# A change to a kernel

A Trainium2 kernel in Tile. Each change is traced through the code before it is run; then its result is given, and at the end why.

## The inputs

From the reference program:

~~~python
D_MODEL = 1024
BATCH = 1
SEQ = 128
DEPTH = 2
DEC_BATCH = 1
DEC_SEQ = 1024
PAST_LEN = 128
GRID_W = 64
N_EVEN = (DEPTH + 1) // 2
N_ODD = DEPTH // 2
CONV_CH = D_MODEL // 2
FOURIER_CH = D_MODEL - CONV_CH
FOURIER_GROUPS = 4
FOURIER_GROUP_CH = FOURIER_CH // FOURIER_GROUPS
SSM_GROUP_CH = 16
SSM_GROUPS = D_MODEL // SSM_GROUP_CH
SSM_STATE = 64
D_FF = ((8 * D_MODEL + 3 * 256 - 1) // (3 * 256)) * 256
N_MOD = 6
RMS_EPS = 1e-6
LAMBDA_RE_MAX = -1e-4
kernel_name = 'bidir_conv_fourier_s5_prefix_dit'
_drawn_inputs = setup_inputs
def setup_inputs(seed: int = 0) -> dict:
    key = jax.random.key(seed)
    ks = jax.random.split(key, 24)
    f32 = jnp.float32
    def nrm(k, shape, s):
        return s * jax.random.normal(k, shape, f32)
    G, P, Hg = SSM_GROUPS, SSM_STATE, SSM_GROUP_CH
    lam_shape = (N_ODD, 2, G, P)
    return {
        'x_prompt': nrm(ks[0], (BATCH, SEQ, D_MODEL), 1.0),
        'x_sample': nrm(ks[1], (DEC_BATCH, DEC_SEQ, D_MODEL), 1.0),
        'state_ssm': nrm(ks[2], (DEC_BATCH, N_ODD, 2, G, P, 2), 0.5),
        'c': nrm(ks[3], (DEC_BATCH, D_MODEL), 1.0),
        'c_ctx': nrm(ks[4], (D_MODEL,), 1.0),
        'w_ada': nrm(ks[5], (DEPTH, D_MODEL, N_MOD * D_MODEL), 0.5 * D_MODEL ** -0.5),
        'b_ada': nrm(ks[6], (DEPTH, N_MOD * D_MODEL), 0.02),
        'norm1_g': 1.0 + nrm(ks[7], (DEPTH, D_MODEL), 0.02),
        'norm2_g': 1.0 + nrm(ks[8], (DEPTH, D_MODEL), 0.02),
        'final_g': 1.0 + nrm(ks[9], (D_MODEL,), 0.02),
        'w_in_mix': nrm(ks[10], (N_EVEN, D_MODEL, 3 * CONV_CH + FOURIER_CH), D_MODEL ** -0.5),
        'w_conv': nrm(ks[11], (N_EVEN, 3, CONV_CH), 3 ** -0.5),
        'w_out_mix': nrm(ks[12], (N_EVEN, CONV_CH + FOURIER_CH, D_MODEL), (CONV_CH + FOURIER_CH) ** -0.5),
        'ssm_lambda_re': -0.5 + nrm(ks[13], lam_shape, 0.01),
        'ssm_lambda_im': math.pi * jnp.arange(P, dtype=f32) + nrm(ks[14], lam_shape, 0.01),
        'ssm_log_step': jax.random.uniform(ks[15], (N_ODD, 2, G), f32, math.log(1e-3), math.log(1e-1)),
        'ssm_b_re': nrm(ks[16], (N_ODD, 2, G, P, Hg), (2 * Hg) ** -0.5),
        'ssm_b_im': nrm(ks[17], (N_ODD, 2, G, P, Hg), (2 * Hg) ** -0.5),
        'ssm_c_re': nrm(ks[18], (N_ODD, 2, G, Hg, P), (2 * P) ** -0.5),
        'ssm_c_im': nrm(ks[19], (N_ODD, 2, G, Hg, P), (2 * P) ** -0.5),
        'ssm_d': nrm(ks[20], (N_ODD, D_MODEL), 1.0),
        'w_glu': nrm(ks[21], (N_ODD, D_MODEL, 2 * D_MODEL), D_MODEL ** -0.5),
        'w_ffn_in': nrm(ks[22], (DEPTH, D_MODEL, 2 * D_FF), D_MODEL ** -0.5),
        'w_ffn_out': nrm(ks[23], (DEPTH, D_FF, D_MODEL), D_FF ** -0.5),
    }
def setup_inputs(seed=0):
    import zlib
    import numpy as np
    out = dict(_drawn_inputs(seed))
    spreads = {}
    factors = {'norm1_g': 2.916,
     'norm2_g': 7.542,
     'final_g': 8.098,
     'ssm_lambda_re': 20.704,
     'ssm_c_re': 21.6,
     'state_ssm': 8.0,
     'ssm_c_im': 8.0}
    for name, (base, spread) in spreads.items():
        noise = np.random.default_rng([zlib.crc32(name.encode()), seed]).standard_normal(out[name].shape)
        drawn = base * np.exp(spread * noise) if base else spread * noise
        out[name] = __import__('jax').numpy.asarray(drawn.astype(out[name].dtype))
    for name, factor in factors.items():
        out[name] = (out[name] * factor).astype(out[name].dtype)
    return out
~~~

## The kernel

This version passes the check below. Parts that the changes do not touch are left out, as marked.

~~~python
import math
from contextlib import ExitStack
import numpy as np
import concourse.bass as bass
import concourse.tile as tile
from concourse import mybir
from concourse.masks import make_identity
from concourse._compat import with_exitstack
F32 = mybir.dt.float32
F32R = mybir.dt.float32r
I32 = mybir.dt.int32
AF = mybir.ActivationFunctionType
OP = mybir.AluOpType
PSUM = bass.MemoryType.PSUM
DRAM = bass.MemoryType.DRAM
D = 1024
NF = D // 128
LAT = 1024
CTX = 128
TOK = LAT + CTX
CW = 384
NCH = TOK // CW
DFF = 2816
NH = DFF // 128
GRID = 64
EPS = 1e-6
T8 = 8
NC_LAT = LAT // T8
NC_CTX = CTX // T8
UW = NC_CTX + 1 + NC_LAT
W = UW + 1
LX = NC_CTX + 1
SLOT = 8 * W
def segs(ch):
    lo, hi = ch * CW, (ch + 1) * CW
    out = []
    if lo < LAT:
        out.append((lo, min(hi, LAT), 0))
    if hi > LAT:
        out.append((max(lo, LAT), hi, 1))
    return out
@with_exitstack
# ... lines 43 to 49 left out
):
    nc = tc.nc
    V, S, G, PE = nc.vector, nc.scalar, nc.gpsimd, nc.tensor
    uid = [0]
    def nm(p):
        uid[0] += 1
        return f"{p}{uid[0]}"
    const = ctx.enter_context(tc.tile_pool(name="const", bufs=1))
    dram = ctx.enter_context(tc.tile_pool(name="dram", bufs=1, space=DRAM))
    psp = ctx.enter_context(tc.tile_pool(name="psp", bufs=1, space=PSUM))
    wp = ctx.enter_context(tc.tile_pool(name="wp", bufs=2))
    xp = ctx.enter_context(tc.tile_pool(name="xp", bufs=8))
    sqp = ctx.enter_context(tc.tile_pool(name="sqp", bufs=3))
    rqp = ctx.enter_context(tc.tile_pool(name="rqp", bufs=16))
    def bank(p="mm"):
        return psp.tile([128, 512], F32, tag="mm", name=nm(p), bufs=6)
    def aux(p="ax"):
        return psp.tile([128, 512], F32, tag="ax", name=nm(p), bufs=2)
    def xtile(p="x"):
        return xp.tile([128, TOK], F32, tag="x", name=nm(p))
    ident = const.tile([128, 128], F32, name="ident")
    make_identity(nc, ident)
    ones = const.tile([128, 1], F32, name="ones")
    V.memset(ones, 1.0)
    vec_a = const.tile([128, 96], F32, name="vec_a")
    vec_b = const.tile([128, 64], F32, name="vec_b")
    modt = [const.tile([128, 48, 2], F32, name=f"modt{l}") for l in range(2)]
    scale_t = [const.tile([128, 4, 8, 2], F32, name=f"scalet{l}") for l in range(2)]
    cond = const.tile([128, 8, 32], F32, name="cond")
    sel = const.tile([128, 2], F32, name="sel")
    N1, N2, FG, WC = 0, 16, 32, 40
    NVB = 52
    def load_w(src, k0, nk, c0, ncol):
        raw = wp.tile([128, 1024], F32, tag="wraw", name=nm("wraw"))
        r3 = raw[:, :nk * ncol].rearrange("p (k c) -> p k c", k=nk)
        nc.sync.dma_start(r3, src[k0 * 128:(k0 + nk) * 128, c0:c0 + ncol].rearrange("(k p) c -> p k c", p=128))
        hi = wp.tile([128, 1024], F32R, tag="whi", name=nm("whi"))
        lo = wp.tile([128, 1024], F32R, tag="wlo", name=nm("wlo"))
        n = nk * ncol
        S.activation(hi[:, :n], raw[:, :n], AF.Copy)
        V.tensor_sub(lo[:, :n], raw[:, :n], hi[:, :n].bitcast(F32))
        return (hi[:, :n].rearrange("p (k c) -> p k c", k=nk), lo[:, :n].rearrange("p (k c) -> p k c", k=nk))
    def mm3(ps, w, wk, wc, xs, start, stop):
        wh = w[0][:, wk, wc:wc + 128]
        wl = w[1][:, wk, wc:wc + 128]
        PE.matmul(ps, wh, xs[0], start=start, stop=False)
        PE.matmul(ps, wh, xs[1], start=False, stop=False)
        PE.matmul(ps, wl, xs[0], start=False, stop=stop)
    def gemm_tile(w, wc, h, ch):
        ps = bank()
        for k in range(NF):
            mm3(ps[:, :CW], w, k, wc, h[k][ch], k == 0, k == NF - 1)
        return ps[:, :CW]
    class Pools:
        def __init__(self, hp, act, tmp, nt=4, na=24, ns=0):
            self.hp, self.act, self.tmp, self.nt, self.na, self.ns = hp, act, tmp, nt, na, ns
        def a(self, p, dt=F32):
            return self.act.tile([128, CW], dt, tag="a", name=nm(p), bufs=self.na)
        def h(self, p, dt=F32):
            return self.hp.tile([128, CW], dt, tag="h", name=nm(p), bufs=48)
        def s(self, p, dt=F32):
            return self.act.tile([128, CW], dt, tag="s", name=nm(p), bufs=self.ns) if self.ns else self.a(p, dt)
        def t(self, p):
            return self.tmp.tile([128, CW], F32, tag="tmp", name=nm(p), bufs=self.nt)
        def pair(self, p, src, lo_eng=None, alloc=None):
            alloc = alloc or self.h
            hi, lo = alloc(p + "h", F32R), alloc(p + "l", F32R)
            S.activation(hi, src, AF.Copy)
            (lo_eng or V).tensor_sub(lo, src, hi.bitcast(F32))
            return hi, lo
    def rsqrt(v, n):
        i1 = rqp.tile([128, 12], I32, tag="rq", name=nm("rq"))
        i2 = rqp.tile([128, 12], I32, tag="rq", name=nm("rq"))
        a = rqp.tile([128, 12], F32, tag="rq", name=nm("rq"))
        V.tensor_scalar(i1[:, :n], v.bitcast(I32), 1, None, op0=OP.arith_shift_right)
        V.tensor_scalar(i2[:, :n], i1[:, :n], -1.0, 1597463007.0, op0=OP.mult, op1=OP.add)
        y = i2[:, :n].bitcast(F32)
        for _ in range(3):
            V.tensor_mul(a[:, :n], y, y)
            V.scalar_tensor_tensor(a[:, :n], a[:, :n], -0.5, v, op0=OP.mult, op1=OP.mult)
            V.scalar_tensor_tensor(y, a[:, :n], 1.5, y, op0=OP.add, op1=OP.mult)
        return y
    class Norm:
        def __init__(self, P):
            self.P, self.r, self.sq = P, {}, {}
            self.ssq = [sqp.tile([128, CW], F32, tag="ssq", name=nm("ssq")) for _ in range(NCH)]
        def add(self, xt, f, ch):
            lo, hi = ch * CW, (ch + 1) * CW
            if f == 0:
                S.activation(self.ssq[ch], xt[:, lo:hi], AF.Square)
                return
            sq = self.P.s("sq")
            S.activation(sq, xt[:, lo:hi], AF.Square)
            if f < NF - 1:
                G.tensor_add(self.ssq[ch], self.ssq[ch], sq)
            else:
                self.sq[ch] = sq
        def finish(self, ch):
            ps = aux("nst")
            sq = self.sq.pop(ch)
            for j in range(3):
                for part in (self.ssq[ch], sq):
                    PE.matmul(ps[:, j:j + 1], part[:, j * 128:(j + 1) * 128], ones, start=part is not sq, stop=part is sq)
            v = rqp.tile([128, 12], F32, tag="rq", name=nm("v"))
            V.tensor_scalar(v[:, :3], ps[:, :3], 1.0 / D, EPS, op0=OP.mult, op1=OP.add)
            self.r[ch] = rsqrt(v[:, :3], 3)
        def scale(self, ch):
            return spread(self.r[ch])
    def spread(r):
        rb = aux("nrb")
        for j in range(3):
            PE.transpose(rb[:, j * 128:(j + 1) * 128], r[:, j:j + 1].to_broadcast([128, 128]), ident)
        return rb
    def modulated(P, rb, ch, xs, l, which, h):
        sc = scale_t[l]
        lo, hi = ch * CW, (ch + 1) * CW
        for f in range(NF):
            t = P.t("t")
            V.tensor_mul(t, xs[f][:, lo:hi], rb[:, :CW])
            for a, b, s in segs(ch):
                S.activation(t[:, a - lo:b - lo], t[:, a - lo:b - lo], AF.Identity,
                             scale=sc[:, which, f, s:s + 1], bias=modt[l][:, 24 * which + f, s:s + 1])
            h[f][ch] = P.pair("h", t, G if f % 2 else V)
    def newh():
        return [[None] * NCH for _ in range(NF)]
    def vectors(P):
        ra = P.t("ra")[:, :128]
        nc.scalar.dma_start(ra[:96], b_ada.rearrange("l (r p) -> (l r) p", p=128))
        pa = aux()
        PE.transpose(pa[:, :96], ra[:96], ident[:96, :96])
        V.tensor_copy(vec_a, pa[:, :96])
        rb = P.t("rb")[:, :128]
        nc.scalar.dma_start(rb[0:8], c.rearrange("o (r p) -> (o r) p", p=128))
        nc.scalar.dma_start(rb[8:16], c_ctx.rearrange("(r p) -> r p", p=128))
        nc.scalar.dma_start(rb[16:32], norm1_g.rearrange("l (r p) -> (l r) p", p=128))
        nc.scalar.dma_start(rb[32:48], norm2_g.rearrange("l (r p) -> (l r) p", p=128))
        nc.scalar.dma_start(rb[48:56], final_g.rearrange("(r p) -> r p", p=128))
        nc.scalar.dma_start(rb[56:68], w_conv.rearrange("o t (r p) -> (o t r) p", p=128))
        pb = aux()
        PE.transpose(pb[:, :68], rb[:68], ident[:68, :68])
        V.tensor_copy(vec_b[:, :NVB], pb[:, 16:68])
        V.memset(cond, 0.0)
        S.activation(cond[:, :, 0:2], pb[:, :16].rearrange("p (s k) -> p k s", s=2), AF.Silu)
        V.memset(sel, 0.0)
        for j in range(4):
            V.tensor_copy(sel[32 * j:32 * j + 2, :], ident[32 * j:32 * j + 2, 32 * j:32 * j + 2])
    def ada_slice(P, l, s, eng=None):
        ps = aux("ada")
        for k in range(8):
            raw = P.s("araw")
            (eng or nc.sync).dma_start(raw, w_ada[l, k * 128:(k + 1) * 128, s * CW:(s + 1) * CW])
            j = k % 4
            PE.matmul(ps[32 * j:32 * j + 32, :CW], cond[:, k, :], raw, start=(k < 4), stop=(k >= 4))
        row = P.t("arow")
        S.activation(row, ps[:, :CW], AF.Copy)
        po = aux("adat")
        for i in range(3):
            PE.matmul(po[:, 2 * i:2 * i + 2], row[:, 128 * i:128 * i + 128], sel, start=True, stop=True)
        V.tensor_add(modt[l][:, 3 * s:3 * s + 3, :], po[:, :6].rearrange("p (i s) -> p i s", s=2),
                     vec_a[:, 48 * l + 3 * s:48 * l + 3 * s + 3, None].to_broadcast([128, 3, 2]))
    def ada_load(pool, l, s):
        raw = pool.tile([128, 8, 128], F32, tag="araw", name=nm("araw"), bufs=1)
        nc.scalar.dma_start(raw, w_ada[l, :, s * 128:s * 128 + 128].rearrange("(k p) c -> p k c", p=128))
        return raw
    def ada_block(P, l, s, raw):
        ps = aux("ada")
        for k in range(8):
            j = k % 4
            PE.matmul(ps[32 * j:32 * j + 32, :128], cond[:, k, :], raw[:, k, :], start=(k < 4), stop=(k >= 4))
        row = P.t("arow")[:, :128]
        S.activation(row, ps[:, :128], AF.Copy)
        po = aux("adat")
        PE.matmul(po[:, 0:2], row, sel, start=True, stop=True)
        V.tensor_scalar(modt[l][:, s, :], po[:, 0:2], vec_a[:, 48 * l + s:48 * l + s + 1], None, op0=OP.add)
    def ada_scale(l, which):
        V.tensor_scalar(scale_t[l][:, which], modt[l][:, 24 * which + 8:24 * which + 16, :], 1.0, None, op0=OP.add)
        g0 = (N1 if which == 0 else N2) + 8 * l
        V.tensor_mul(scale_t[l][:, which], scale_t[l][:, which],
                     vec_b[:, g0:g0 + 8, None].to_broadcast([128, 8, 2]))
    def gate(l, which, f, s):
        return modt[l][:, 24 * which + 16 + f, s:s + 1]
    sgn_col = const.tile([128, 1], F32, name="sgn_col")
    nc.scalar.dma_start(sgn_col, dft_edge)
    def mixer(P, big, x, h, norm2, hn):
        def bslot(p):
            return big.tile([128, TOK], F32, tag="b", name=nm(p))
        small = P.tmp.tile([128, 256], F32, tag="dsm", name="dsm", bufs=1)
        nc.scalar.dma_start(small, dft_small)
        z = []
        zps = P.tmp.tile([128, 512], F32, tag="zps", name="zps", bufs=1)
        zed = P.tmp.tile([128, 4, 2], F32, tag="zed", name="zed", bufs=1)
        s_l = 1.0 / math.sqrt(LAT * 128)
        def four_in(i):
            w = load_w(w_in_mix[0], 0, NF, 1536 + i * 128, 128)
            ft = bslot("f")
            for ch in range(NCH):
                S.activation(ft[:, ch * CW:(ch + 1) * CW], gemm_tile(w, 0, h, ch), AF.Copy)
            fo = bslot("ff")
            V.tensor_add(fo[:, 1:512], ft[:, 1:512], ft[:, 1023:512:-1])
            V.tensor_copy(fo[:, 0:513:512], ft[:, 0:513:512])
            V.memset(fo[:, 513:514], 0.0)
            V.tensor_sub(fo[:, 514:1025], ft[:, 1:512], ft[:, 1023:512:-1])
            return ft, fo
        def channel_dft(i, ft, fo):
            zt = [P.a("z") for _ in range(3)]
            for g in range(3):
                ps = aux("cd")
                for j in range(3):
                    q = 3 * g + j
                    src = ft[:, LAT:TOK] if q == 8 else fo[:, q * 128 + (q >= 4):q * 128 + 128 + (q >= 4)]
                    PE.matmul(ps[:, j * 128:(j + 1) * 128], src, small[:, 128:256] if 4 <= q < 8 else small[:, 0:128],
                              start=True, stop=True)
                S.activation(zt[g], ps[:, :CW], AF.Copy)
            ps = aux("cd")
            PE.matmul(ps[:, :128], ft[:, LAT:TOK], small[:, 128:256], start=True, stop=True)
            PE.matmul(ps[:, 128:129], small[:, :128], fo[:, 512:513], start=True, stop=True)
            S.activation(zps[:, i * 128:(i + 1) * 128], ps[:, :128], AF.Copy, scale=-1.0)
            S.activation(zed[:, i, 0:1], ps[:, 128:129], AF.Copy, scale=s_l)
            S.activation(zed[:, i, 1:2], ps[:, 128:129], AF.Copy, scale=-s_l)
            z.append([zt[q // 3][:, (q % 3) * 128:(q % 3 + 1) * 128] for q in range(9)])
        def conv_part(i):
            wg = load_w(w_in_mix[0], 0, NF, i * 128, 128)
            wv = load_w(w_in_mix[0], 0, NF, 1024 + i * 128, 128)
            qs = []
            for ch in range(NCH):
# ... lines 275 to 279 left out
                for a, b, s in segs(ch):
# ... lines 281 to 285 left out
                    V.scalar_tensor_tensor(qv[:, :, :wd - 1], pv[:, :, 1:], vec_b[:, WC + 8 + i:WC + 9 + i],
                                           qv[:, :, :wd - 1], op0=OP.mult, op1=OP.add)
                qs.append(q)
            wo = load_w(w_in_mix[0], 0, NF, 512 + i * 128, 128)
            for ch in range(NCH):
# ... lines 291 to 301 left out
        for i in range(1, 4):
            ada_slice(P, 0, 8 + 2 * i, nc.scalar)
            cv.append(conv_part(i))
            ada_slice(P, 0, 9 + 2 * i, nc.scalar)
        ada_scale(0, 1)
        dc = [bslot("dc") for _ in range(4)]
        for half in range(2):
            for m, src in enumerate((dft_cos, dft_sin)):
                nc.scalar.dma_start(dc[2 * m + half][:, :1024].rearrange("p (k c) -> p k c", k=2),
                                    src[half * 256:(half + 1) * 256].rearrange("(k p) c -> p k c", p=128))
# ... lines 312 to 334 left out
        for ch in range(NCH):
            for o in range(NF):
                w = load_w(w_out_mix[0], 0, NF, o * 128, 128)
                update(x, o, ch, gemm_tile(w, 0, y, ch), 0, 0)
                norm2.add(x[o], o, ch)
                if ch and o == 0:
                    norm2.finish(ch - 1)
                if ch and o == 1:
                    modulated(P, norm2.scale(ch - 1), ch - 1, x, 0, 1, hn)
        norm2.finish(NCH - 1)
        modulated(P, norm2.scale(NCH - 1), NCH - 1, x, 0, 1, hn)
    def update(x, o, ch, ps, l, which):
        for a, b, s in segs(ch):
            V.scalar_tensor_tensor(x[o][:, a:b], ps[:, a - ch * CW:b - ch * CW], gate(l, which, o, s),
                                   x[o][:, a:b], op0=OP.mult, op1=OP.add)
    def ffn(P, l, x, h, norm_next, steps=None, nsteps=0, at_end=None, per_chunk=None):
        hid = {}
        done = [0.0, 0.0]
        def pump(work):
            done[0] += work
            while steps is not None and done[1] < nsteps * min(1.0, done[0] / (NH * NCH * 2 * 24 + NH * NF * NCH * 3)):
                done[1] += 1
                next(steps, None)
        def inner(j):
            wg = load_w(w_ffn_in[l], 0, NF, j * 128, 128)
            wu = load_w(w_ffn_in[l], 0, NF, DFF + j * 128, 128)
            hid[j] = []
            for ch in range(NCH):
                sg = P.t("sg")
                S.activation(sg, gemm_tile(wg, 0, h, ch), AF.Silu)
                pump(24)
                V.tensor_mul(sg, sg, gemm_tile(wu, 0, h, ch))
                hid[j].append(P.pair("hid", sg, alloc=P.a))
                pump(24)
        def outer(j0, last):
# ... lines 370 to 372 left out
            for o, ch in order:
# ... lines 374 to 377 left out
                if last:
                    norm_next.add(x[o], o, ch)
                    if ch and o == 2:
                        norm_next.finish(ch - 1)
                    if ch and o == 4 and per_chunk:
                        per_chunk(ch - 1)
                    if ch == NCH - 1 and o == NF - 1:
                        norm_next.finish(ch)
                pump(6)
            hid.pop(j0), hid.pop(j0 + 1)
        for j in range(NH):
            inner(j)
            if j >= 2 and j % 2 == 0:
                outer(j - 2, False)
        if steps is not None:
# ... lines 393 to 397 left out
    rho = const.tile([128, 64], F32, name="rho")
    e_d = dram.tile([8, 2, 128, 1024], F32, name="e_d")
    f_d = dram.tile([8, 2, 128, 1024], F32, name="f_d")
    t_d = dram.tile([8, 2, 128, 8 * W], F32, name="t_d")
    m_d = dram.tile([8, 16, T8, 8, 128], F32, name="m_d")
    u_d = dram.tile([8, 128, T8, UW], F32, name="u_d")
    yd_d = dram.tile([8, 128, T8, UW], F32, name="yd_d")
    x_d = dram.tile([8, 128, TOK], F32, name="x_d")
    def exp_poly(P, x, n):
        def t(p, dt=F32):
            return P.s(p, dt)[:, :n]
# ... lines 409 to 412 left out
        V.tensor_scalar(k, k, -12582912.0, None, op0=OP.add)
        yield
        V.scalar_tensor_tensor(r, k, -0.693359375, xc, op0=OP.mult, op1=OP.add)
        V.scalar_tensor_tensor(r, k, 2.12194440e-4, r, op0=OP.mult, op1=OP.add)
        cs = [1.0 / math.factorial(i) for i in range(8)]
        V.tensor_scalar(p, r, cs[7], None, op0=OP.mult)
        for i in range(6, 0, -1):
            V.scalar_tensor_tensor(p, p, cs[i], r, op0=OP.add, op1=OP.mult)
            if i % 3 == 1:
                yield
        V.tensor_scalar(k, k, 127.0, 8388608.0, op0=OP.add, op1=OP.mult)
        V.tensor_copy(ki, k)
        V.scalar_tensor_tensor(p, p, 1.0, ki.bitcast(F32), op0=OP.add, op1=OP.mult)
        return p
    def sincos(P, a, n):
        def t(p):
            return P.s(p)[:, :n]
# ... lines 430 to 433 left out
        for bits in (8, 8, 8):
            e = math.floor(math.log2(rest))
            q = 2.0 ** (e - bits + 1)
            parts.append(math.floor(rest / q) * q)
            rest -= parts[-1]
        parts.append(rest)
        V.tensor_scalar(k, a, 1.0 / two_pi, 12582912.0, op0=OP.mult, op1=OP.add)
        V.tensor_scalar(k, k, -12582912.0, None, op0=OP.add)
        V.scalar_tensor_tensor(r, k, -parts[0], a, op0=OP.mult, op1=OP.add)
        yield
        for q in parts[1:]:
            V.scalar_tensor_tensor(r, k, -q, r, op0=OP.mult, op1=OP.add)
        yield
        V.tensor_mul(z, r, r)
        c_s = [(-1.0) ** i / math.factorial(2 * i + 1) for i in range(9)]
        c_c = [(-1.0) ** i / math.factorial(2 * i) for i in range(10)]
        V.tensor_scalar(sn, z, c_s[8], None, op0=OP.mult)
        for i in range(7, 0, -1):
            V.scalar_tensor_tensor(sn, sn, c_s[i], z, op0=OP.add, op1=OP.mult)
            if i % 3 == 1:
                yield
        V.scalar_tensor_tensor(sn, sn, 1.0, r, op0=OP.add, op1=OP.mult)
        V.tensor_scalar(cn, z, c_c[9], None, op0=OP.mult)
        for i in range(8, 0, -1):
            V.scalar_tensor_tensor(cn, cn, c_c[i], z, op0=OP.add, op1=OP.mult)
            if i % 3 == 1:
                yield
        V.tensor_scalar(cn, cn, 1.0, None, op0=OP.add)
        return sn, cn
    def state_layout(dst0, dst1, dup):
        ps = aux("sl")
        PE.transpose(ps[:, :128], dup, ident)
        V.tensor_copy(dst0, ps[0:64, 0:64])
        V.tensor_copy(dst1, ps[64:128, 64:128])
    class Tables:
        def __init__(self, pool):
            def t(n, k):
                return pool.tile([128, k, 64], F32, name=n, bufs=1)
            self.pf = [t("pf0", 10), t("pf1", 10)]
            self.pe = [t("pe0", 8), t("pe1", 8)]
            self.t2 = [t("t20", 8), t("t21", 8)]
            self.w = [t("w0", 1), t("w1", 1)]
        def build(self, P, pool):
            def sm(p, k=1):
                return pool.tile([128, k, 64], F32, tag=p, name=nm(p), bufs=1)
            lam = []
            for i, src in enumerate((ssm_lambda_re, ssm_lambda_im)):
                dup = pool.tile([128, 128], F32, tag="dup", name=nm("dup"), bufs=2)
# ... lines 482 to 484 left out
                state_layout(lm[0:64, 0, :], lm[64:128, 0, :], dup)
                lam.append(lm)
            st = sm("st")
            for d in range(2):
                nc.scalar.dma_start(st[64 * d:64 * d + 64, 0, :],
                                    ssm_log_step[0, d:d + 1, :].to_broadcast([64, 64]))
            yield
            step = yield from exp_poly(P, st[:, 0, :], 64)
            V.tensor_scalar(lam[0], lam[0], -1e-4, None, op0=OP.min)
            ang, a4 = sm("ang", 11), sm("a4", 4)
# ... lines 495 to 498 left out
            for m in range(1, 4):
                V.tensor_scalar(a4[:, m, :], a4[:, 0, :], float(2 ** m), None, op0=OP.mult)
            yield
            pw = [sm("pw0", 9), sm("pw1", 9)]
            mag = (yield from exp_poly(P, a4.rearrange("p k g -> p (k g)"), 256)).rearrange("p (k g) -> p k g", g=64)
            V.tensor_copy(rho, mag[:, 3, :])
            V.memset(pw[0][:, 0, :], 1.0)
            V.memset(pw[1][:, 0, :], 0.0)
            yield
            for r0, r1 in ((0, 4), (4, 8), (8, 11)):
                n = (r1 - r0) * 64
                sn, cn = yield from sincos(P, ang[:, r0:r1, :].rearrange("p k g -> p (k g)"), n)
                for m in range(r0, r1):
                    s1 = sn[:, (m - r0) * 64:(m - r0 + 1) * 64]
# ... lines 513 to 516 left out
                    if m >= 3:
                        V.tensor_copy(self.t2[0][:, m - 3, :], c1)
                        V.tensor_copy(self.t2[1][:, m - 3, :], s1)
                yield
            tm = sm("tm")
            for e, i, j in ((3, 2, 1), (5, 4, 1), (6, 4, 2), (7, 4, 3)):
# ... lines 523 to 527 left out
                V.tensor_add(pw[1][:, e, :], pw[1][:, e, :], tm[:, 0, :])
                yield
            for i in range(2):
                V.memset(self.pf[i][0:64, 9, :], 0.0)
# ... lines 532 to 550 left out
            V.tensor_mul(self.w[1], self.w[1], dn)
            yield
    def cmul(dst, a, b, c, d, tmp, op):
        V.tensor_mul(dst, a, b)
        V.tensor_mul(tmp, c, d)
        V.tensor_tensor(dst, dst, tmp, op=op)
    def table_steps(P, pool, tb):
        dcol = pool.tile([64, 32], F32, name="dcol", bufs=1)
        idb = pool.tile([64, 16], F32, name="idb", bufs=1)
# ... lines 560 to 563 left out
        def wt(p):
            return pool.tile([128, CW], F32, tag="wt", name=nm(p), bufs=4)
        def fetch(f):
            raw, nat = [], []
            for i in range(2):
                br = pool.tile([128, 8, 16], F32, tag=f"br{i}", name=nm("br"), bufs=1)
                cn = P.s("cn")[:, :128]
                for d in range(2):
                    bsrc = (ssm_b_re, ssm_b_im)[i]
                    csrc = (ssm_c_re, ssm_c_im)[i]
                    nc.scalar.dma_start(br[64 * d:64 * d + 64], bsrc[0, d, 8 * f:8 * f + 8].rearrange("g p c -> p g c"))
                    nc.scalar.dma_start(cn[:, 64 * d:64 * d + 64],
                                        csrc[0, d, 8 * f:8 * f + 8].rearrange("g c p -> (g c) p"))
                raw.append(br)
                nat.append(cn)
            return raw, nat
        def prepare(f, raw, nat):
            ps = aux("ct")
            ct, bb = [], []
            for i in range(2):
                PE.transpose(ps[:, 128 * i:128 * i + 128], nat[i], ident)
            for i in range(2):
                ctt = pool.tile([128, 8, 16], F32, tag=f"ct{i}", name=nm("ct"), bufs=1)
                S.activation(ctt.rearrange("p g c -> p (g c)"), ps[:, 128 * i:128 * i + 128], AF.Copy)
                ct.append(ctt)
                bb.append(pool.tile([128, 8, 16], F32, tag=f"bb{i}", name=nm("bb"), bufs=1))
            w = [tb.w[i][:, 0, 8 * f:8 * f + 8, None].to_broadcast([128, 8, 16]) for i in range(2)]
            tmp = P.s("tb")[:, :128].rearrange("p (g c) -> p g c", c=16)
            cmul(bb[0], raw[0], w[0], raw[1], w[1], tmp, OP.subtract)
            cmul(bb[1], raw[0], w[1], raw[1], w[0], tmp, OP.add)
            return ct, bb
        def batch(f, q, ct, bb):
            g0, l0 = 8 * f + 2 * q, 2 * q
            B = [bb[i][:, l0:l0 + 2, :, None].to_broadcast([128, 2, 16, 8]) for i in range(2)]
            C = [ct[i][:, l0:l0 + 2, None, :].to_broadcast([128, 2, 10, 16]) for i in range(2)]
            pe = [tb.pe[i][:, :, g0:g0 + 2].rearrange("p t g -> p g t")[:, :, None, :].to_broadcast([128, 2, 16, 8])
                  for i in range(2)]
            pf = [tb.pf[i][:, :, g0:g0 + 2].rearrange("p t g -> p g t")[:, :, :, None].to_broadcast([128, 2, 10, 16])
                  for i in range(2)]
            e = [wt("e")[:, :256].rearrange("p (g c t) -> p g c t", g=2, t=8) for _ in range(2)]
            tmp = P.s("tm")[:, :256].rearrange("p (g c t) -> p g c t", g=2, t=8)
            cmul(e[0], pe[0], B[0], pe[1], B[1], tmp, OP.subtract)
            yield
            cmul(e[1], pe[0], B[1], pe[1], B[0], tmp, OP.add)
            yield
            fx = [wt("fx")[:, :320].rearrange("p (g t c) -> p g t c", g=2, t=10) for _ in range(2)]
            tmp = P.s("tm")[:, :320].rearrange("p (g t c) -> p g t c", g=2, t=10)
            cmul(fx[0], C[0], pf[0], C[1], pf[1], tmp, OP.subtract)
            yield
            V.tensor_mul(fx[1], C[0], pf[1])
            V.tensor_mul(tmp, C[1], pf[0])
            fl = fx[1].rearrange("p g t c -> p (g t c)")
            V.scalar_tensor_tensor(fl, fl, -1.0, tmp.rearrange("p g t c -> p (g t c)"), op0=OP.mult, op1=OP.subtract)
            ps = aux("et")
            for i in range(2):
                for g in range(2):
                    PE.transpose(ps[:, 256 * i + 128 * g:256 * i + 128 * g + 128],
                                 e[i][:, g].rearrange("p c t -> p (c t)"), ident)
            for i in range(2):
                eo = P.s("eo")[:, :256]
                S.activation(eo, ps[:, 256 * i:256 * i + 256], AF.Copy)
                nc.sync.dma_start(e_d[f, i, :, l0 * 128:l0 * 128 + 256], eo)
            yield
            tt = [wt("tt")[:, :2 * W].rearrange("p (g c) -> p g c", g=2) for _ in range(2)]
            V.memset(tt[0][:, :, 0:1], 1.0)
            V.memset(tt[1][:, :, 0:1], 0.0)
            t2 = [tb.t2[i][:, :, g0:g0 + 2].rearrange("p k g -> p g k") for i in range(2)]
            for i in range(2):
                V.tensor_copy(tt[i][:, :, 1:2], t2[i][:, :, 0:1])
            def level(k):
                n = min(2 ** k, W - 2 ** k)
                o = 2 ** k
                cb = [t2[i][:, :, k:k + 1].to_broadcast([128, 2, n]) for i in range(2)]
                tmp = P.s("tm")[:, :2 * n].rearrange("p (g c) -> p g c", g=2)
                cmul(tt[0][:, :, o:o + n], tt[0][:, :, 0:n], cb[0], tt[1][:, :, 0:n], cb[1], tmp, OP.subtract)
                cmul(tt[1][:, :, o:o + n], tt[1][:, :, 0:n], cb[0], tt[0][:, :, 0:n], cb[1], tmp, OP.add)
            level(1)
            for i in range(2):
                fo = P.s("fo")[:, :256]
                S.activation(fo.rearrange("p (g c t) -> p g t c", g=2, c=16), fx[i][:, :, 1:9, :], AF.Copy)
                nc.sync.dma_start(f_d[f, i, :, l0 * 128:l0 * 128 + 256], fo)
            pk = [aux("pk"), aux("pk")]
            for d, s0 in ((0, 0), (1, 2)):
                for g in range(2):
                    for i in range(2):
                        PE.matmul(pk[d][32 * g:32 * g + 16, 0:128], bb[i][64 * d:64 * d + 64, l0 + g, :],
                                  fx[i][64 * d:64 * d + 64, g, s0:s0 + 8, :].rearrange("p t c -> p (t c)"),
                                  start=(i == 0), stop=(i == 1))
            yield
            for k in (2, 3, 4):
                level(k)
                yield
            ko = P.s("ko")
            for g in range(2):
                r = slice(32 * g, 32 * g + 16)
                S.activation(ko[r, 0:128], pk[1][r, 0:128], AF.Copy)
                S.activation(ko[r, 128:240], pk[0][r, 16:128], AF.Copy)
                V.tensor_add(ko[r, 112:128], ko[r, 112:128], pk[0][r, 0:16])
                V.scalar_tensor_tensor(ko[r, 112:128], idb[r, :], dcol[r, g0 // 2:g0 // 2 + 1], ko[r, 112:128],
                                       op0=OP.mult, op1=OP.add)
                ko4 = ko[r, 0:240].rearrange("p (l c) -> p l c", c=16)
                for t0 in (0, 3, 6):
                    nt = min(3, T8 - t0)
                    mo = P.s("mo")
                    for t in range(t0, t0 + nt):
                        S.activation(mo[r, (t - t0) * 128:(t - t0) * 128 + 128].rearrange("p (c t) -> p t c", c=16),
                                     ko4[:, 7 - t:15 - t, :], AF.Copy)
                    nc.sync.dma_start(m_d[f, :, t0:t0 + nt, l0 + g, :],
                                      mo[r, :nt * 128].rearrange("p (t n) -> p t n", t=nt))
            yield
            for k in (5, 6, 7):
                level(k)
                yield
            for i in range(2):
                nc.sync.dma_start(t_d[f, i, :, l0 * W:(l0 + 2) * W], tt[i].rearrange("p g c -> p (g c)"))
        nxt = fetch(0)
        raw, ns = ada_load(pool, 1, 0), 0
        for f in range(8):
            ct, bb = prepare(f, *nxt)
            yield
            for q in range(4):
                if q == 1 and f < 7:
                    nxt = fetch(f + 1)
                yield from batch(f, q, ct, bb)
                for _ in range(1 + q % 2):
                    ada_block(P, 1, ns, raw)
                    ns += 1
                    yield
                    if ns < 48:
                        raw = ada_load(pool, 1, ns)
    class S5In:
        def __init__(self, pool, x, norm):
            self.pool, self.x, self.norm = pool, x, norm
            self.us = [pool.tile([128, SLOT], F32, tag=tag, name=nm("u"), bufs=S5.BUFS[tag])[:, :T8 * UW]
                       .rearrange("p (t c) -> p t c", t=T8) for tag in ("D", "D", "D", "D", "re", "re", "re", "tp")]
            for f in range(NF):
                self.last = G.memset(self.us[f][:, :, NC_CTX:LX], 0.0)
        def chunk(self, ch, then=None):
            lo, hi = ch * CW, (ch + 1) * CW
            rb = self.norm.scale(ch)
            for f in range(NF):
                t = self.pool.tile([128, CW], F32, tag="t", name=nm("t"), bufs=4)
                V.tensor_mul(t, self.x[f][:, lo:hi], rb[:, :CW])
                for a, b, s in segs(ch):
                    c0 = 0 if s else LX + a // T8
                    S.activation(self.us[f][:, :, c0:c0 + (b - a) // T8],
                                 t[:, a - lo:b - lo].rearrange("p (c t) -> p t c", t=T8), AF.Identity,
                                 scale=scale_t[1][:, 0, f, s:s + 1], bias=modt[1][:, f, s:s + 1])
                if ch == NCH - 1:
                    nc.sync.dma_start(u_d[f], self.us[f])
                    if f < 2:
                        then(f)
    class S5:
        def __init__(self, pool, x):
            self.pools, self.x = [pool], x
            self.st, self.e, self.tab, self.u, self.m, self.d0, self.zp = {}, {}, {}, {}, {}, {}, {}
            self.smask = pool.tile([128, W], F32, name="smask", bufs=1)
            G.memset(self.smask, 1.0)
            G.memset(self.smask[:, 0:1], 0.0)
            G.memset(self.smask[0:64, LX:LX + 1], 0.0)
            G.memset(self.smask[64:128, NC_LAT + 1:NC_LAT + 2], 0.0)
            for f in range(2):
                self.load_t(f)
            self.decay(0)
        def begin(self, P, pool):
            self.P = P
            self.pools.append(pool)
            self.fin = [P.tmp.tile([128, 64], F32, name=f"fin{i}", bufs=1) for i in range(2)]
            self.fz = [[P.tmp.tile([128, 1024], F32, name=f"fz{d}{i}", bufs=1) for i in range(2)] for d in range(2)]
            self.load_e(0)
        def states(self):
            P = self.P
            self.h0 = [P.tmp.tile([128, 2, 64], F32, name=f"h0{i}", bufs=1) for i in range(2)]
            nat = P.t("nat")[:, :128].rearrange("p (s r) -> p s r", r=2)
            nc.scalar.dma_start(nat, state_ssm[0, 0].rearrange("d g p r -> (d g) p r"))
            for i in range(2):
                dup = P.t("dup")[:, :128]
                for q in range(2):
                    S.activation(dup[:, 64 * q:64 * q + 64], nat[:, :, i], AF.Copy)
                G.memset(self.h0[i], 0.0)
                state_layout(self.h0[i][0:64, 1, :], self.h0[i][64:128, 0, :], dup)
            for i in range(2):
# ... lines 746 to 750 left out
        BUFS = {"U": 3, "T": 4, "d0": 2, "D": 4, "re": 3, "tp": 1, "yz": 4}
        def t(self, tag, p):
            return self.pools[tag in ("U", "yz")].tile([128, SLOT], F32, tag=tag, name=nm(p),
                                                                         bufs=self.BUFS[tag])
        @staticmethod
        def g3(t, w=W):
            return t[:, :8 * w].rearrange("p (g c) -> p g c", g=8)
        def load_e(self, f):
            e = []
            for i in range(2):
                et = wp.tile([128, 1024], F32, tag=("wraw", "whi")[i], name=nm("E"))
                nc.sync.dma_start(et, e_d[f, i])
                e.append(et)
            self.e[f] = e
        def load_t(self, f):
            tt = []
            for i in range(2):
                ttt = self.t("T", "T")
                nc.sync.dma_start(ttt, t_d[f, i])
                tt.append(ttt)
            self.tab[f] = tt
        def load_in(self, f):
            u = self.t("U", "U")
            nc.sync.dma_start(self.g3(u, UW), bass.AP(tensor=u_d.tensor, offset=u_d[f].offset,
                                                      ap=[[UW, 128], [16 * T8 * UW, 8], [1, UW]]))
            self.u[f] = self.g3(u, UW)
        def load_out(self, f):
            m = wp.tile([128, 1024], F32, tag="wlo", name=nm("M"))
            nc.sync.dma_start(m, m_d[f].rearrange("c t g n -> (c t) (g n)"))
            for d in range(2):
                for i in range(2):
                    nc.sync.dma_start(self.fz[d][i][64 * d:64 * d + 64], f_d[f, i, 64 * d:64 * d + 64])
            self.m[f] = m
        def decay(self, f):
            d0 = self.t("d0", "d0")
            for g in range(8):
                S.activation(self.g3(d0)[:, g, :], self.smask, AF.Copy, scale=rho[:, 8 * f + g:8 * f + g + 1])
            self.d0[f] = d0
        def front(self, f):
            u3 = self.u[f]
            e, tt = self.e.pop(f), self.tab.pop(f)
            ds = [self.t("D", "D") for _ in range(2)]
            for i in range(2):
# ... lines 794 to 806 left out
        def rot(self, tt, a, b, op_re, op_im):
            re, tmp = self.t("re", "re"), self.t("tp", "tp")
            V.tensor_mul(re, tt[0], a)
            V.tensor_mul(tmp, tt[1], b)
            V.tensor_tensor(re, re, tmp, op=op_re)
            V.tensor_mul(b, tt[0], b)
            V.tensor_mul(a, tt[1], a)
            V.tensor_tensor(b, b, a, op=op_im)
            return re, b
        def scan(self, f):
            tt, ds = self.st[f]
            d0 = self.d0.pop(f)
            r = self.rot(tt, ds[0], ds[1], OP.add, OP.subtract)
            for i in range(2):
                V.tensor_tensor_scan(r[i], d0, r[i], 0.0, op0=OP.mult, op1=OP.add)
            z = self.rot(tt, r[0], r[1], OP.subtract, OP.add)
            self.st[f] = z
        def back(self, f):
            z, u3, m = self.st.pop(f), self.u.pop(f), self.m.pop(f)
            yt = self.t("yz", "y")
            for b0, nb in ((0, 3), (3, 3), (6, 2)):
# ... lines 828 to 846 left out
        def gelu(self, f):
            zt = xtile("z")
            zv = self.g3(self.zp.pop(f), UW)
            S.activation(zt[:, :LAT].rearrange("p (t c) -> p t c", t=T8), zv[:, :, LX:], AF.Gelu_apprx_tanh)
            S.activation(zt[:, LAT:].rearrange("p (t c) -> p t c", t=T8), zv[:, :, :NC_CTX], AF.Gelu_apprx_tanh)
            return zt
        def spill(self, f):
            xs = self.t("yz", "xs")
            for a, b in ((0, LAT), (LAT, TOK)):
                G.tensor_scalar(xs[:, a:b].rearrange("p (t c) -> p t c", t=T8),
                                self.x[f][:, a:b].rearrange("p (c t) -> p t c", t=T8), 1.0, 0.0, op0=OP.mult, op1=OP.add)
            nc.gpsimd.dma_start(x_d[f], xs[:, :TOK])
        def run(self, after):
            z = []
            self.front(0)
            for f in range(NF):
# ... lines 863 to 874 left out
                if f > 1:
                    z.append(self.gelu(f - 2))
                with tc.issue_after(after.ins if hasattr(after, "ins") else after):
                    self.spill(f)
# ... lines 879 to 881 left out
    def states_out(P, fin):
        st = P.t("st")[0:64, :256].rearrange("g (d p r) -> g d p r", d=2, r=2)
        for i in range(2):
            ps = aux("fin")
            PE.transpose(ps[:64, :128], fin[i], ident)
            V.tensor_copy(st[:, :, :, i], ps[:64, :128].rearrange("g (d p) -> g d p", d=2))
        nc.sync.dma_start(new_state[0, 0].rearrange("d g p r -> g d (p r)"),
                          st.rearrange("g d p r -> g d (p r)"))
    def glu(P, z, x, norm, hn):
        for ch in range(NCH):
            for i in range(NF):
# ... lines 893 to 902 left out
                norm.add(x[i], i, ch)
                if ch and i == 0:
                    norm.finish(ch - 1)
                    modulated(P, norm.scale(ch - 1), ch - 1, x, 1, 1, hn)
        norm.finish(NCH - 1)
        modulated(P, norm.scale(NCH - 1), NCH - 1, x, 1, 1, hn)
    def final_out(P, op, norm, x, ch):
        r = norm.r[ch]
        lo = ch * CW
        for half in range(2):
# ... lines 913 to 919 left out
            for j in range(3):
                o = op.tile([128, 512], F32, tag="o", name=nm("o"))
# ... lines 922 to 934 left out
    with ExitStack() as right:
        hp = right.enter_context(tc.tile_pool(name="hp", bufs=1, side="right", reuse_waits="tile"))
        with tc.tile_pool(name="act0", bufs=1, reuse_waits="tile") as act, \
                tc.tile_pool(name="tmp0", bufs=2, reuse_waits="tile") as tmp0, tc.tile_pool(name="big0", bufs=5, reuse_waits="tile") as big0:
            P = Pools(hp, act, tmp0, 3)
            vectors(P)
            raws = []
            v9 = rqp.tile([128, 12], F32, tag="rq", name="v9")
            for i in range(9):
                r = [P.a("xr") for _ in range(3)]
                src = x_sample[0, i * 128:(i + 1) * 128, :] if i < 8 else x_prompt[0]
                for q in range(3):
                    n = min(CW, D - q * CW)
                    nc.sync.dma_start(r[q][:, :n], src[:, q * CW:q * CW + n])
                raws.append(r)
            for s in range(6):
                ada_slice(P, 0, s)
            for i in range(9):
                sq = big0.tile([128, TOK], F32, tag="b", name=nm("sq"))
# ... lines 954 to 981 left out
        with tc.tile_pool(name="act1", bufs=1, reuse_waits="tile") as act, \
                tc.tile_pool(name="tmp1", bufs=2, reuse_waits="tile") as tmp1, tc.tile_pool(name="tab", bufs=1, reuse_waits="tile") as tab:
            P = Pools(hp, act, tmp1, 3, 18, 5)
            n3 = Norm(P)
            tb = Tables(tab)
            def fill():
                with tc.tile_pool(name="tb0", bufs=5, reuse_waits="tile") as tb0:
                    yield from tb.build(P, tb0)
                with tc.tile_pool(name="wk", bufs=1, reuse_waits="tile") as wk:
                    g = table_steps(P, wk, tb)
                    yield from g
                    ada_scale(1, 0)
                    ada_scale(1, 1)
                    yield
            s5 = {}
            def at_end():
                right.pop_all().close()
                s5["big"] = right.enter_context(tc.tile_pool(name="big1", bufs=1, side="right", reuse_waits="tile"))
                s5["run"] = S5(s5["big"], x)
                s5["in"] = S5In(s5["big"], x, n3)
            def per_chunk(ch):
                s5["in"].chunk(ch)
# ... lines 1004 to 1008 left out
        with tc.tile_pool(name="big2", bufs=1, reuse_waits="tile") as big2, \
                tc.tile_pool(name="tmp2", bufs=2, reuse_waits="tile") as tmp2:
            P = Pools(None, None, tmp2)
# ... lines 1012 to 1017 left out
    with tc.tile_pool(name="hp1", bufs=1, side="right", reuse_waits="tile") as hp, \
            tc.tile_pool(name="act2", bufs=1, reuse_waits="tile") as act, tc.tile_pool(name="tmp3", bufs=2, reuse_waits="tile") as tmp3, \
            tc.tile_pool(name="outp", bufs=6, reuse_waits="tile") as outp:
        P = Pools(hp, act, tmp3)
# ... lines 1022 to 1037 left out
        ffn(P, 1, x, h, n5, per_chunk=lambda ch: final_out(P, outp, n5, x, ch))
# ... lines 1039 to 1052 left out
_INS = ['x_prompt', 'x_sample', 'state_ssm', 'c', 'c_ctx', 'w_ada', 'b_ada', 'norm1_g', 'norm2_g', 'final_g',
        'w_in_mix', 'w_conv', 'w_out_mix', 'ssm_lambda_re', 'ssm_lambda_im', 'ssm_log_step',
        'ssm_b_re', 'ssm_b_im', 'ssm_c_re', 'ssm_c_im', 'ssm_d', 'w_glu', 'w_ffn_in', 'w_ffn_out']
_OUTS = [('y_prompt', (1, 128, 1024)), ('y_sample', (1, 1024, 1024)), ('new_state', (1, 1, 2, 64, 64, 2))]
def kernel(**inputs):
    import concourse.bacc as _bacc
    from concourse.bass_utils import run_bass_kernel_spmd as _run
    nc = _bacc.Bacc("TRN2", target_bir_lowering=False, num_devices=1)
    arrays, args = {}, {}
    data = [(n, np.ascontiguousarray(inputs[n])) for n in _INS] + list(dft_constants().items())
    for name, a in data:
        arrays[f"in_{name}_dram"] = a
        args[name] = nc.dram_tensor(f"in_{name}_dram", a.shape, mybir.dt.from_np(a.dtype), kind="ExternalInput").ap()
    for name, shape in _OUTS:
        args[name] = nc.dram_tensor(f"out_{name}_dram", shape, F32, kind="ExternalOutput").ap()
# ... lines 1068 to 1072 left out
~~~

## The check

Each version is built for the chip and then run in the instruction-level simulator with its race detector on. The run must end, and the outputs must be finite and agree with the reference within bounds. A version can fail by a data race, a semaphore race, a deadlock, NaN or inf, wrong values, a read of memory that it has not written, or a refusal by the build. The simulator fills memory that was never written with NaN and refuses most reads of bytes that still belong to an earlier tile. Tile gives a tile its slot at its first write; tiles of one tag take their slots in the order in which the code first writes them, while other ready work may be reordered; a deadlock over slots is found when the kernel is built.

## Change 1, to the kernel above

~~~diff
--- before.py
+++ after.py
@@ -216,8 +216,9 @@
         for k in range(8):
             j = k % 4
             PE.matmul(ps[32 * j:32 * j + 32, :128], cond[:, k, :], raw[:, k, :], start=(k < 4), stop=(k >= 4))
-        row = P.t("arow")[:, :128]
+        row = P.s("arow")[:, :128]
         S.activation(row, ps[:, :128], AF.Copy)
+        yield
         po = aux("adat")
         PE.matmul(po[:, 0:2], row, sel, start=True, stop=True)
         V.tensor_scalar(modt[l][:, s, :], po[:, 0:2], vec_a[:, 48 * l + s:48 * l + s + 1], None, op0=OP.add)
@@ -614,6 +615,7 @@
             V.tensor_mul(tmp, C[1], pf[0])
             fl = fx[1].rearrange("p g t c -> p (g t c)")
             V.scalar_tensor_tensor(fl, fl, -1.0, tmp.rearrange("p g t c -> p (g t c)"), op0=OP.mult, op1=OP.subtract)
+            yield
             ps = aux("et")
             for i in range(2):
                 for g in range(2):
@@ -623,7 +625,6 @@
                 eo = P.s("eo")[:, :256]
                 S.activation(eo, ps[:, 256 * i:256 * i + 256], AF.Copy)
                 nc.sync.dma_start(e_d[f, i, :, l0 * 128:l0 * 128 + 256], eo)
-            yield
             tt = [wt("tt")[:, :2 * W].rearrange("p (g c) -> p g c", g=2) for _ in range(2)]
             V.memset(tt[0][:, :, 0:1], 1.0)
             V.memset(tt[1][:, :, 0:1], 0.0)
@@ -642,6 +643,9 @@
                 fo = P.s("fo")[:, :256]
                 S.activation(fo.rearrange("p (g c t) -> p g t c", g=2, c=16), fx[i][:, :, 1:9, :], AF.Copy)
                 nc.sync.dma_start(f_d[f, i, :, l0 * 128:l0 * 128 + 256], fo)
+            yield
+            level(2)
+            yield
             pk = [aux("pk"), aux("pk")]
             for d, s0 in ((0, 0), (1, 2)):
                 for g in range(2):
@@ -649,8 +653,7 @@
                         PE.matmul(pk[d][32 * g:32 * g + 16, 0:128], bb[i][64 * d:64 * d + 64, l0 + g, :],
                                   fx[i][64 * d:64 * d + 64, g, s0:s0 + 8, :].rearrange("p t c -> p (t c)"),
                                   start=(i == 0), stop=(i == 1))
-            yield
-            for k in (2, 3, 4):
+            for k in (3, 4, 5):
                 level(k)
                 yield
             ko = P.s("ko")
@@ -670,8 +673,7 @@
                                      ko4[:, 7 - t:15 - t, :], AF.Copy)
                     nc.sync.dma_start(m_d[f, :, t0:t0 + nt, l0 + g, :],
                                       mo[r, :nt * 128].rearrange("p (t n) -> p t n", t=nt))
-            yield
-            for k in (5, 6, 7):
+            for k in (6, 7):
                 level(k)
                 yield
             for i in range(2):
@@ -684,13 +686,16 @@
             for q in range(4):
                 if q == 1 and f < 7:
                     nxt = fetch(f + 1)
-                yield from batch(f, q, ct, bb)
-                for _ in range(1 + q % 2):
-                    ada_block(P, 1, ns, raw)
-                    ns += 1
+                for i, _ in enumerate(batch(f, q, ct, bb)):
+                    if i == 0 or (i == 9 and q % 2):
+                        ada = ada_block(P, 1, ns, raw)
+                        next(ada)
+                        ns += 1
+                    elif i == 2 or (i == 11 and q % 2):
+                        next(ada, None)
+                        if ns < 48:
+                            raw = ada_load(pool, 1, ns)
                     yield
-                    if ns < 48:
-                        raw = ada_load(pool, 1, ns)
     class S5In:
         def __init__(self, pool, x, norm):
             self.pool, self.x, self.norm = pool, x, norm
~~~

### Trace

1. The hunks in order.
 - `ada_block`: `row` moves from tag "tmp" (P.t) to tag "s" (P.s); a `yield` after the `S.activation` makes it a generator split into a first half (tag "ax" tile `ps`, `row`) and a second half (`po`, tag "ax", write of `modt`).
 - `batch`, before `ps = aux("et")`: a `yield` is added.
 - `batch`, after the `e_d` store: a `yield` is removed.
 - `batch`, after the `f_d` store: `yield`, `level(2)`, `yield` are added before the `pk` tiles.
 - `batch`: the `yield` after the `pk` matmuls goes; the loop becomes (3, 4, 5).
 - `batch`: the `yield` after the `m_d` store goes; the loop becomes (6, 7).
 - driver: `yield from batch` and the trailing ada loop become an `enumerate` loop with ada halves at indices 0, 2, 9, 11.

2. How many yields does the new `batch` give? In order: after `e[0]` (index 0), after `e[1]` (1), after `fx[0]` (2), before `et` (3), after the `f_d` store (4), after `level(2)` (5), after levels 3, 4, 5 (6, 7, 8), after levels 6, 7 (9, 10). That is 11 yields, indices 0 to 10. The old form: `e[0]`, `e[1]`, `fx[0]`, after the `e_d` store, after `pk`, levels 2, 3, 4, after `m_d`, levels 5, 6, 7: 12 yields, indices 0 to 11. Does the printed diff hide another yield? The left-out lines inside the generator region are 560 to 563, before `wt`; the body of `batch` is printed whole. The `level` helper has no yield. A recount of the hunks agrees: 12 old, minus 3 removed, plus 3 added would be 12, so the removals and additions need listing. Removed: after `e_d`, after `pk`, after `m_d`: 3. Added: before `et`, and two around `level(2)`: 3. Loops: old (2,3,4) and (5,6,7) give 6; new (3,4,5) and (6,7) give 5. So 12 - 3 + 3 - 1 = 11. The highest index is 10.

3. What then happens with `elif i == 2 or (i == 11 and q % 2)`? Index 11 is never reached. For q = 1 and q = 3, `next(ada)` at i = 9 runs the first half of a second block, and `ns` advances, but `next(ada, None)` at i == 11 does not run. At the next batch, i = 0, `ada = ada_block(P, 1, ns, raw)` replaces the suspended generator, which is discarded. Its second half, the `PE.matmul(po[:, 0:2], row, sel, ...)` and the `V.tensor_scalar(modt[l][:, s, :], ...)`, is never emitted.

4. Which `s` are lost? Trace with `raw = ada_load(pool, 1, 0), ns = 0`, f = 0.
 - q = 0: i = 0 issues block 0's first half, ns = 1; i = 2 finishes block 0 and loads slice 1. i = 9: q % 2 is 0, nothing.
 - q = 1: i = 0 block 1 first half, ns = 2; i = 2 finishes it and loads slice 2. i = 9: block 2 first half with the slice 2 raw, ns = 3. No index 11.
 - q = 2: i = 0 block 3 first half, but `raw` still holds slice 2; ns = 4; i = 2 finishes `modt[1][:, 3, :]` with slice 2's product plus `vec_a` of column 3, and loads slice 4.
 - q = 3: block 4 correct, load 5; i = 9 block 5 first half, ns = 6, dropped.
 - f = 1, q = 0: block 6 with slice 5's raw, finished into `modt[1][:, 6, :]`.
 Per f, ns goes up by 6, giving 48 in all over 8 values of f. Unwritten columns: s = 2, 5, 8, ..., 47, sixteen of them. Wrongly fed columns: s = 3, 6, ..., 45.

5. Does anything else write `modt[1]` columns 2, 5, and so on? `modt` is made by `const.tile([128, 48, 2], ...)` with no memset printed. `ada_slice(P, 0, s)` and `ada_slice(P, 0, 8 + 2 * i, ...)` pass l = 0. The printed writers for l = 1 are `ada_block(P, 1, ns, raw)` only. Left-out lines (954 to 981, 1004 to 1037) cannot be seen; the passing driver fills all 48 columns here (6 per f, 8 values of f), which leaves no need for another writer.

6. Is the unwritten memory read? After `yield from g`, `ada_scale(1, 0)` runs: `V.tensor_scalar(scale_t[l][:, which], modt[l][:, 24 * which + 8:24 * which + 16, :], 1.0, ...)`, columns 8 to 15 with which = 0. Columns 8, 11 and 14 have no writer. The bytes are in the "const" pool with bufs=1, allocated in the kernel's own tile, partly written by the other columns. The simulator holds NaN there. So the read returns NaN, which goes on to `scale_t[1]`, then in `S5In.chunk` as the `scale` of an AF.Identity, and into `u_d`. Likewise `bias=modt[1][:, f, s:s + 1]` with f = 2 and f = 5. How the check names this is the open point: a read of never-written memory, or a NaN arising on the way. The tile itself is owned and partly written, so there is no foreign owner for an ownership refusal; the NaN fill shows itself when an instruction reads or yields non-finite values.

7. Is there an earlier failure at build, such as a deadlock over slots? The dropped generator leaves `ps` and `row` as tiles whose last access is the first half: `ps` (tag "ax", bufs 2) is read by the Copy into `row`; `row` is written and never read. Releases depend on all accessors, so both free after that Copy. A write to `row` with no reader is harmless in itself.

8. Does the split hold an "ax" or "s" slot across a need for more? Tag "s" has ns = 5 (`Pools(hp, act, tmp1, 3, 18, 5)`). Between i = 0 and i = 2, `row` is live together with the P.s tile `tmp` (the `e` one, shared by both cmuls), and the `fx` `tmp` is made. Live at once: `row`, `tmp`, perhaps the next `tmp`: under 5. Slots are taken in the written order, and nothing `row` needs in order to be freed (the `po` matmul) waits on a sixth later "s" tile. `fetch` also takes two "cn" tiles, held until `prepare(f + 1)`. With q = 1 they stay live to the end of f: 2 + `row` + `fx` tmp = 4, and the older `tmp` frees by its own reader. In `batch` later, `mo`, `eo`, `fo` and `ko` rotate: `ko` + 2 `cn` + `mo` leaves one. At q = 1, 3 the i = 9 `row` is dead after its write. This closes without a cycle; `sq` of the FFN's last pass is held in `self.sq` until `finish`, with its release by the `finish` matmul depending on no later "s" tile.

9. Other reorderings: `level(2)` before `pk` needs `tt` columns 0 to 3, written by the memsets, the first copies and `level(1)`; `level(5)` before `ko` touches only `tt`. Is `raw` with bufs=1 replaced too early? `ada_load` at i = 2 comes after the block's matmuls in written order, and Tile orders the overwrite. For `aux`: the "et" tile comes after `po` has been evacuated in written order. The step `next(ada)` returns normally, since `ada_block` yields once, so no StopIteration arises.

10. Weighing. The schedule is irrelevant: sixteen columns of `modt[1]` are never written, on every run, and `ada_scale(1, 0)` reads columns 8, 11 and 14. Stale-`raw` columns would by themselves be wrong finite values, but the first read of unwritten bytes precedes any output comparison. Between the two namings, the tile is allocated in place and the fill is NaN. The cause is a read of never-written memory; its symptom is the NaN seen by that Vector instruction or downstream in `scale_t`. The forecast is a failure as a read of unwritten memory, with NaN as the near alternative.

Verdict before the run: it reads memory that it has not written, or goes out of bounds (chance of passing: 2 in 100).

### Result

The version read memory that it had not written, or went out of bounds.

~~~text
RuntimeError: Attempt to read data for sbuf tensor modt1_85 (id: 11) accessed memory that's partially uninitialized
~~~

## Trying a fix

Steps 2 to 6 found it: the partially uninitialized `modt1_85` is `modt[1]`. `batch` ends at index 10, so `i == 11` never completes the block begun at index 9. The second half needs a reached index; 10 restores its write and the next `raw` load.

~~~diff
--- before.py
+++ after.py
@@ -692,5 +692,5 @@
                         next(ada)
                         ns += 1
-                    elif i == 2 or (i == 11 and q % 2):
+                    elif i == 2 or (i == 10 and q % 2):
                         next(ada, None)
                         if ns < 48:
~~~

Each f now starts and finishes six blocks, 48 in all, each fed by its own slice. At index 9 `row` shares tag "s" with two `cn` tiles and the `level(7)` temporary: four of five slots. No block half falls between the `pk` matmuls and their evacuation, so the two "ax" slots close no cycle. The left-out step total may exceed the 360 yields, but `next(steps, None)` tolerates exhaustion. Hidden faults remain a small risk. Chance of passing: 90 in 100.

The patched version passed the check.

The run confirms that all of `modt[1]` is written before it is read and that outputs agree; the patched version was not run on a chip. The patch cures the fault. It gives up one index between the halves begun at index 9. The forecast's 360 is the count of `table_steps` alone: `fill` also yields in `tb.build` and once at its end, and the total it is set against is in left-out lines.

## Why change 1 failed

A started generator emits the code after its `yield` only when it is advanced again; rebinding `ada` drops that code without an error. This comes from the generator code, and the message bears it out. Before the change, `ada_block` was a plain function, so each call emitted both halves however often `batch` yielded. A chip would be harmed too (not run): the missing instructions are in no program, so the modulation would use whatever those bytes held.

The trace in hindsight. Steps 2 to 4 and 6 decided it. The message names the tile but no columns, and the result settles step 6's open point of naming: a refused read, not a later NaN. Step 2 says "A recount of the hunks agrees: 12 old, minus 3 removed, plus 3 added would be 12", before the loops' loss of one is taken off; the step itself reaches 11. Step 8's remark on `sq` partly rests on left-out FFN lines. Its remark that the `row` from index 9 is dead after its write held only for the failing version: in the patched version the matmul at index 10 reads it, and the build found no deadlock. Step 9 says that `level(5)` "touches only `tt`", which is false: it also reads `t2` and writes a temporary of tag "s", though it shares no tile with `ko`. Step 5 also leaned on left-out lines, which the message bears out for at least part of the tile.

To carry over. When a driver steps a generator by hard-coded yield indices, recount the yields after every moved `yield` or loop bound, and check that each started half has an index at which its second half is really emitted.
